# A change to a kernel

A Trainium2 kernel in Tile for eight cores. Each change is traced through the code before it is run; then its result is given, and at the end why.

## The inputs

From the reference program:

~~~python
D_MODEL = 1024
BATCH = 1
SEQ = 512
DEPTH = 2
HEAD_DIM = 64
EPS = 1e-6
NEG_INF = -1e30
GRID_W = 64
A_HEADS = 8
A_KV_HEADS = 2
A_GROUP = A_HEADS // A_KV_HEADS
Q_BLOCK = 128
ROPE_THETA = 10000.0
B_GROUPS = 3
B_HEADS_PER_GROUP = 4
B_HEADS = B_GROUPS * B_HEADS_PER_GROUP
B_WINDOWS = (128, 512, 2048)
B_DILATIONS = (1, 4, 16)
N_BUCKETS = 32
MAX_DISTANCE = 1024
C_HEADS = 8
C_HEAD_DIM = 64
C_INNER = C_HEADS * C_HEAD_DIM
C_GROUPS = 2
C_STATE = 128
C_CONV = 5
C_CHUNK = 128
A_Q = A_HEADS * HEAD_DIM
A_KV = A_KV_HEADS * HEAD_DIM
A_OUT = A_Q
B_QKV = B_HEADS * HEAD_DIM
B_OUT = B_HEADS_PER_GROUP * HEAD_DIM
C_BC = C_GROUPS * C_STATE
C_XBC = C_INNER + 2 * C_BC
N_BRANCH = 3
SPLIT_WIDTHS = (A_Q, A_KV, A_KV, A_OUT,
                B_QKV, B_QKV, B_QKV, B_OUT,
                C_INNER, C_INNER, C_BC, C_BC, C_HEADS, C_HEADS,
                N_BRANCH * D_MODEL)
D_IN_PROJ = sum(SPLIT_WIDTHS)
kernel_name = "hybrid_gated_parallel_encoder"
~~~

The reference program's inputs, by name, type and shape, before any split over the cores:

~~~text
x: bfloat16 [1, 512, 1024]
c: bfloat16 [1, 1024]
norm_w: bfloat16 [2, 1024]
w_ada: bfloat16 [2, 1024, 3072]
b_ada: bfloat16 [2, 3072]
w_in: bfloat16 [2, 1024, 8464]
b_gate: bfloat16 [2, 3072]
q_norm_a: bfloat16 [2, 64]
k_norm_a: bfloat16 [2, 64]
q_norm_b: bfloat16 [2, 64]
k_norm_b: bfloat16 [2, 64]
rel_bias: bfloat16 [32, 12]
conv_w: bfloat16 [2, 5, 1024]
conv_b: bfloat16 [2, 1024]
a_log: bfloat16 [2, 2, 8]
dt_bias: bfloat16 [2, 2, 8]
d_skip: bfloat16 [2, 8]
ssm_norm_w: bfloat16 [2, 512]
w_proj_a: bfloat16 [2, 512, 1024]
w_proj_b: bfloat16 [2, 256, 1024]
w_proj_c: bfloat16 [2, 512, 1024]
w_out: bfloat16 [2, 1024, 1024]
~~~

## The kernel

This version passes the check below. Parts that the changes do not touch are left out, as marked.

~~~python
import math
import numpy as np
import ml_dtypes
from concourse import mybir, bass
BF = mybir.dt.bfloat16
F32 = mybir.dt.float32
I32 = mybir.dt.int32
AF = mybir.ActivationFunctionType
ALU = mybir.AluOpType
AX = mybir.AxisListType
R8 = ("core_a", "core_b", "hbm")
GROUPS = [list(range(8))]
NPBF = ml_dtypes.bfloat16
EPS = 1e-6
def input_shard_spec():
    return {
        "x": (None, R8, None),
        "w_ada": (None, None, R8),
        "b_ada": (None, R8),
        "b_gate": (None, R8),
    }
def _t5_bucket(rel):
    nb, max_exact = 16, 8
    ret = np.where(rel > 0, nb, 0)
    n = np.abs(rel)
    nf = np.maximum(n, 1).astype(np.float32)
    large = max_exact + (
        np.log(nf / np.float32(max_exact)) / np.float32(math.log(1024 / max_exact)) * np.float32(nb - max_exact)
    ).astype(np.int32)
    large = np.minimum(large, nb - 1)
    return ret + np.where(n < max_exact, n, large)
def _consts():
# ... lines 33 to 61 left out
    rope = np.stack([cos, sin], 1).reshape(4, 128, 2, 64).transpose(1, 2, 0, 3)
# ... lines 63 to 71 left out
    sel = np.zeros((2, 260), np.float32)
# ... lines 73 to 77 left out
def kernel(tc, ins, outs):
    nc = tc.nc
    V, S, G, T = nc.vector, nc.scalar, nc.gpsimd, nc.tensor
    consts = {k: nc.inline_tensor(v, name="cst_" + k) for k, v in _consts().items()}
    pid = nc.sync.partition_id()
    c64 = pid * 64
    g64 = (pid & 4) * 16
    g128 = (pid & 4) * 32
# ... lines 86 to 92 left out
    with contextlib.ExitStack() as st:
        PC = st.enter_context(tc.sbuf_pool(name="const", bufs=1))
        PW = st.enter_context(tc.sbuf_pool(name="wts", bufs=1))
        PW1 = st.enter_context(tc.sbuf_pool(name="wts1", bufs=1))
        PB = st.enter_context(tc.sbuf_pool(name="work", bufs=1))
        PB2 = st.enter_context(tc.sbuf_pool(name="work2", bufs=2))
        PS = st.enter_context(tc.psum_pool(name="ps", bufs=1))
        DR = st.enter_context(tc.tile_pool(name="dr", bufs=1, space=bass.MemoryType.DRAM))
        def mm(shape=(128, 512), dt=F32):
            return PS.tile(list(shape), dt, name="mm", tag="mm", bufs=3)
        def pt(shape=(128, 512), dt=F32):
            return PS.tile(list(shape), dt, name="pt", tag="pt", bufs=2)
        def acc(shape=(128, 512), dt=F32):
            return PS.tile(list(shape), dt, name="acc", tag="acc", bufs=1)
        def sbig():
            return PS.tile([128, 1024], F32, name="sbig", tag="sbig", bufs=1)
        def cdma(name, shape, dt, eng=None):
            t = PC.tile(shape, dt, name="c_" + name)
            (eng or nc.scalar).dma_start(out=t[:], in_=consts[name][:, :])
            return t
        prm = PC.tile([80, 128], BF, name="prm")
# ... lines 114 to 116 left out
        mge, mle, ident, flip = (masks[:, i * 128:(i + 1) * 128] for i in range(4))
        xin = PB.tile([64, 1024], BF, name="xin", tag="g3")
        nc.sync.dma_start(out=xin[:], in_=ins["x"][0])
        nc.scalar.dma_start(out=prm[8:24, :], in_=ins["norm_w"].rearrange("l (k f) -> (l k) f", f=128))
        nc.scalar.dma_start(out=prm[24:30, :], in_=ins["b_ada"].rearrange("l (k f) -> (l k) f", f=128))
        wada = []
        for l in range(2):
            w = PB.tile([128, 8, 384], BF, name=f"wada{l}", tag=f"t{l}")
            wada.append(w)
        nc.sync.dma_start(out=wada[0][:], in_=ins["w_ada"][0].rearrange("(k p) n -> p k n", p=128))
        def load_win(l):
            w1 = PW.tile([128, 8, 336], BF, name="w1")
            w2 = PW.tile([128, 8, 448], BF, name="w2")
            wf = PW.tile([128, 8, 512], BF, name="wf")
            wm = PW.tile([128, 8, 384], BF, name="wm")
            def seg(dst, off, n):
                nc.sync.dma_start(
                    out=dst, in_=win[l, :, bass.ds(off, n)].rearrange("(k p) n -> p k n", p=128)
                )
            nc.sync.dma_start(
                out=w1[:, :, 320:336], in_=win[l, :, 5376:5392].rearrange("(k p) n -> p k n", p=128)
            )
            seg(w1[:, :, 0:64], c64, 64)
            seg(w1[:, :, 64:128], g64 + 512, 64)
            seg(w1[:, :, 128:192], h64 + 2048, 64)
            seg(w1[:, :, 192:256], g64 + 640, 64)
            seg(w1[:, :, 256:320], h64 + 2816, 64)
            seg(wf[:, :, 0:64], c64 + 3840, 64)
            seg(wf[:, :, 64:128], c64 + 4352, 64)
            seg(wf[:, :, 256:384], g128 + 4864, 128)
            seg(wf[:, :, 384:512], g128 + 5120, 128)
            for g in range(3):
                seg(w2[:, :, g * 64:g * 64 + 64], h64 + (1280 + 256 * g), 64)
            for g in range(1, 3):
                seg(w2[:, :, 128 + g * 64:192 + g * 64], h64 + (2048 + 256 * g), 64)
            for g in range(1, 3):
                seg(w2[:, :, 256 + g * 64:320 + g * 64], h64 + (2816 + 256 * g), 64)
            seg(wf[:, :, 128:192], c64 + 768, 64)
            seg(wf[:, :, 192:256], h64 + 3584, 64)
            seg(wm[:, :, :], pid * 384 + 5392, 384)
            return w1, w2, wf, wm
        def load_proj(l):
            wp = PW1.tile([128, 12, 1024], BF, name="wp")
            wo = PW1.tile([128, 8, 1024], BF, name="wo")
            for j in range(4):
# ... lines 162 to 165 left out
                src = ins["w_proj_b"][l].rearrange("(h j p) n -> j h p n", j=4, p=16)[j]
                for h in range(4):
                    for q in range(2):
                        o = h * 32 + q * 16
                        nc.sync.dma_start(out=wp[o:o + 16, 4 + j, :], in_=src[h])
# ... lines 171 to 174 left out
            for k in range(0, 8, 2):
# ... lines 176 to 180 left out
        W = {0: load_win(0)}
# ... lines 182 to 196 left out
        row = PC.tile([1, 266], BF, name="rowp")
        rowcb = PC.tile([1, 2, 3, 128], BF, name="rowcb")
# ... lines 199 to 208 left out
        identf = cdma("identf", [128, 128], F32)
        sel = cdma("sel", [2, 260], F32)
        ropec = cdma("rope", [128, 512], F32)
        onehot = cdma("onehot", [33, 1536], BF)
        tabs = PC.tile([33, 3], BF, name="tabs")
# ... lines 214 to 218 left out
        onesb = PC.tile([128, 512], BF, name="onesb")
        V.memset(onesb[:], 1.0)
        ones2 = PC.tile([2, 512], F32, name="ones2")
        V.memset(ones2[:], 1.0)
        nhalf = PC.tile([128, 64], F32, name="nhalf")
        V.memset(nhalf[:], -0.5)
        pT = pt((128, 80), BF)
        T.transpose(pT[:, 0:8], prm[0:8, :], ident[0:8, 0:8])
        cth = PC.tile([128, 8], F32, name="cth")
        S.activation(out=cth[:], in_=pT[:, 0:8], func=AF.Tanh, scale=0.5)
        cact = PC.tile([128, 8], BF, name="cact")
        V.scalar_tensor_tensor(out=cact[:], in0=cth[:], scalar=1.0, in1=pT[:, 0:8], op0=ALU.add, op1=ALU.mult)
        pT1 = pt((128, 80), BF)
        T.transpose(pT1[:, 0:30], prm[0:30, :], ident[0:30, 0:30])
        prmA = PC.tile([128, 30], F32, name="prmA")
        V.tensor_copy(prmA[:], pT1[:, 0:30])
        nw = prmA[:, 8:24].rearrange("p (l k) -> p l k", l=2)
        nc.sync.dma_start(out=wada[1][:], in_=ins["w_ada"][1].rearrange("(k p) n -> p k n", p=128))
        mods = PC.tile([128, 6], F32, name="mods")
        for l in range(2):
            pm = pt((128, 8))
            for j in range(3):
                for k in range(8):
                    T.matmul(pm[:, j:j + 1], lhsT=wada[l][:, k, j * 128:(j + 1) * 128], rhs=cact[:, k:k + 1],
                             start=(k == 0), stop=(k == 7))
            V.scalar_tensor_tensor(out=mods[:, 3 * l:3 * l + 3], in0=pm[:, 0:3], scalar=0.5,
                                   in1=prmA[:, 24 + 3 * l:27 + 3 * l], op0=ALU.mult, op1=ALU.add)
        def xchg(dst, src, **kw):
            with tc.collective(replica_groups=GROUPS, shared_outs=[dst], sems=1) as cc:
                inc = cc.remote_dma_broadcast_einops(dst, src, remote_sem=cc.sems[0], **kw)
                cc.wait_inc(cc.sems[0], inc, acquire=[dst])
        modg = PC.tile([128, 8, 6], F32, name="modg")
        xchg(modg[:], mods[:], repeat="R p f -> S p R f")
        mod = PC.tile([128, 2, 24], F32, name="mod")
        for l in range(2):
            V.tensor_copy(mod[:, l, :].rearrange("p (r j) -> p r j", j=3), modg[:, :, 3 * l:3 * l + 3])
        s1 = PC.tile([128, 2, 8], F32, name="s1")
        V.scalar_tensor_tensor(out=s1[:], in0=mod[:, :, 8:16], scalar=1.0, in1=nw, op0=ALU.add, op1=ALU.mult)
        hgate = PC.tile([128, 2, 8], F32, name="hgate")
        V.tensor_scalar(out=hgate[:], in0=mod[:, :, 16:24], scalar1=0.5, scalar2=None, op0=ALU.mult)
        xT = PB.tile([128, 8, 64], F32, name="xT")
        pX = pt((128, 8, 64), BF)
        for k in range(8):
            T.transpose(pX[:, k, :], xin[:, k * 128:(k + 1) * 128], ident[0:64, 0:64])
        V.tensor_copy(xT[:], pX[:])
        def rms_h(l):
            sq = PB.tile([128, 8, 64], BF, name="sqx")
            S.activation(out=sq[:], in_=xT[:], func=AF.Square)
            pr = pt((128, 64))
            for k in range(8):
                T.matmul(pr[:], lhsT=onesb[:, 0:128], rhs=sq[:, k, :], start=(k == 0), stop=(k == 7))
            ms = PB.tile([128, 64], F32, name="msx")
            V.tensor_scalar(out=ms[:], in0=pr[:], scalar1=1.0 / 1024, scalar2=EPS, op0=ALU.mult, op1=ALU.add)
            rs = PB.tile([128, 64], F32, name="rsx")
            G.tensor_tensor(out=rs[:], in0=ms[:], in1=nhalf[:, 0:64], op=ALU.pow)
            xn = PB.tile([128, 8, 64], F32, name="xn", tag="g1")
            V.tensor_tensor(out=xn[:], in0=xT[:], in1=rs[:].unsqueeze(1).to_broadcast([128, 8, 64]), op=ALU.mult)
            h = PB.tile([128, 8, 64], BF, name="hloc")
            for k in range(8):
                V.tensor_scalar(out=h[:, k, :], in0=xn[:, k, :], scalar1=s1[:, l, k:k + 1],
                                scalar2=mod[:, l, k:k + 1], op0=ALU.mult, op1=ALU.add)
            hall = PB.tile([128, 8, 512], BF, name="hall")
            xchg(hall[:], h[:], repeat="R p k t -> S p k (R t)")
            return hall
        hall = rms_h(0)
        pT2 = pt((128, 80), BF)
        T.transpose(pT2[:, 0:78], prm[0:78, :], ident[0:78, 0:78])
        prmT = PC.tile([128, 78], F32, name="prmT")
        V.tensor_copy(prmT[:], pT2[:, 0:78])
        bgh = PC.tile([128, 6], F32, name="bgh")
        V.tensor_scalar(out=bgh[:], in0=prmT[:, 30:36], scalar1=0.5, scalar2=None, op0=ALU.mult)
        wqkb = PC.tile([128, 2], F32, name="wqkb")
        V.scalar_tensor_tensor(out=wqkb[:], in0=prmT[:, 74:76], scalar=0.125, in1=prmT[:, 76:78], op0=ALU.mult, op1=ALU.mult)
        pb = mm((128, 266))
        T.matmul(pb[:], lhsT=onesb[0:1, 0:128], rhs=row[:], start=True, stop=True)
        rowb = PC.tile([128, 266], F32, name="rowb")
        V.tensor_copy(rowb[:], pb[:])
        aneg = PC.tile([128, 2, 2], F32, name="aneg")
        S.activation(out=aneg[:], in_=rowb[:, 0:4].rearrange("p (l d) -> p l d", l=2), func=AF.Exp)
        V.tensor_scalar(out=aneg[:], in0=aneg[:], scalar1=-1.0, scalar2=None, op0=ALU.mult)
        dskd = PC.tile([64, 2, 64], BF, name="dskd")
# ... lines 300 to 302 left out
        cdiag = PC.tile([128, 2, 3, 5, 128], BF, name="cdiag")
# ... lines 304 to 308 left out
        rct = PC.tile([128, 2, 4, 2, 64], BF, name="rct")
        rst = PC.tile([128, 2, 4, 2, 64], BF, name="rst")
        cosv = ropec[:, 0:256].rearrange("p (t f) -> p t f", t=4)
        sinv = ropec[:, 256:512].rearrange("p (t f) -> p t f", t=4)
        for l in range(2):
            for q in range(2):
                w = rowb[:, 10 + 128 * q + 64 * l:74 + 128 * q + 64 * l]
                ws = PB2.tile([128, 64], F32, name="ws")
                V.tensor_scalar(out=ws[:], in0=w, scalar1=(0.125 if q == 0 else 1.0), scalar2=None, op0=ALU.mult)
                G.tensor_tensor(out=rct[:, l, :, q, :], in0=cosv, in1=ws[:].unsqueeze(1).to_broadcast([128, 4, 64]), op=ALU.mult)
                wp_ = PB2.tile([128, 64], F32, name="wp_")
# ... lines 320 to 323 left out
        vsb = PC.tile([1, 1536], BF, name="vsb")
# ... lines 325 to 330 left out
        vdr = DR.tile([1, 1536], BF, name="vdr")
        nc.sync.dma_start(out=vdr[:], in_=vsb[:])
        bias = PC.tile([128, 2, 768], BF, name="biast")
        bw = PC.tile([128, 516], BF, name="bw")
        src = vdr[0:1, 0:1024]
# ... lines 336 to 342 left out
        W[1] = None
        xpad = PB.tile([64, 516], BF, name="xpad")
        bpad = PB.tile([128, 516], BF, name="bpad")
        cpad = PB.tile([128, 516], BF, name="cpad")
        for t_ in (xpad, bpad, cpad):
            V.memset(t_[:, 0:2], 0.0)
            V.memset(t_[:, 514:516], 0.0)
        yB = PB.tile([64, 512], BF, name="yB")
        V.memset(yB[:], 0.0)
        for l in range(2):
# ... lines 353 to 356 left out
            def rstd_small(ssq, n, tag):
                ms = PB2.tile([128, n], F32, name="ms" + tag)
                G.tensor_scalar(out=ms[:], in0=ssq, scalar1=1.0 / 64, scalar2=EPS, op0=ALU.mult, op1=ALU.add)
                rs = PB2.tile([128, n], F32, name="rs" + tag)
                G.tensor_tensor(out=rs[:], in0=ms[:], in1=nhalf[:, 0:n], op=ALU.pow)
                return rs
            qk = PB.tile([128, 4, 3, 64], BF, name="qk")
            vt = PB.tile([128, 4, 128], BF, name="vt")
            xdt = PB.tile([128, 4, 2], F32, name="xdt")
            for t in range(4):
# ... lines 367 to 369 left out
                sq = PB2.tile([128, 3, 64], F32, name="sqa")
                S.activation(out=sq[:], in_=ps[:, 0:192].rearrange("p (a f) -> p a f", a=3), func=AF.Square)
                ssq = PB2.tile([128, 3], F32, name="ssqa")
# ... lines 373 to 381 left out
            ab = PB.tile([128, 4, 2], F32, name="ab")
# ... lines 383 to 385 left out
            dt = PB.tile([128, 4, 2], F32, name="dt")
            V.scalar_tensor_tensor(out=dt[:], in0=xdt[:], scalar=0.0, in1=ab[:], op0=ALU.max, op1=ALU.add)
            aa = PB.tile([128, 4, 2], F32, name="aa")
# ... lines 389 to 392 left out
            csr = PB.tile([2, 512], F32, name="csr", tag="g2")
            V.tensor_tensor_scan(out=csr[:], data0=ones2[:], data1=pa[:], initial=0.0, op0=ALU.mult, op1=ALU.add)
            cs2 = PB.tile([2, 512], F32, name="cs2")
            V.scalar_tensor_tensor(out=cs2[:], in0=pa[:], scalar=sel[:, 256:257], in1=csr[:], op0=ALU.mult, op1=ALU.add)
            crf = PB.tile([128, 512], F32, name="crf")
            crb = PB.tile([128, 512], F32, name="crb")
# ... lines 399 to 407 left out
            ncf = PB.tile([128, 4], F32, name="ncf")
            cbx = PB.tile([128, 4], F32, name="cbx")
            V.tensor_scalar(out=ncf[:], in0=pct[:, :, 0], scalar1=-1.0, scalar2=None, op0=ALU.mult)
            V.tensor_copy(cbx[:], pct[:, :, 1])
            sz = PB.tile([64, 512], BF, name="sz")
            def fm(wsl, n=512):
                ps = mm()
                for k in range(8):
                    T.matmul(ps[0:wsl.shape[2], :], lhsT=wsl[:, k, :], rhs=hall[:, k, :], start=(k == 0), stop=(k == 7))
                return ps
            ps = fm(wf[:, :, 0:128])
            S.copy(out=xpad[:, 2:514], in_=ps[0:64, :])
            tz = PB.tile([128, 512], BF, name="tz")
# ... lines 421 to 426 left out
            def conv(src, a, np_, name):
                ps = mm()
                T.matmul(ps[0:np_, :], lhsT=rowcb[0:1, l, a, 0:np_], rhs=onesb[0:1, :], start=True, stop=False)
                for d in range(5):
                    T.matmul(ps[0:np_, :], lhsT=cdiag[0:np_, l, a, d, 0:np_], rhs=src[:, d:d + 512], start=False, stop=(d == 4))
                tt = PB2.tile([128, 512], F32, name="convt")
                S.activation(out=tt[0:np_, :], in_=ps[0:np_, :], func=AF.Tanh, scale=0.5)
                o = PB.tile([np_, 512], BF, name=name)
                V.scalar_tensor_tensor(out=o[:], in0=tt[0:np_, :], scalar=1.0, in1=ps[0:np_, :], op0=ALU.add, op1=ALU.mult)
                return o
# ... lines 437 to 439 left out
            qr = PB.tile([128, 4, 2, 64], BF, name="qr")
            rt = PB.tile([128, 4, 2, 64], BF, name="rt")
# ... lines 442 to 451 left out
            qaT = PB.tile([64, 512], BF, name="qaT")
            kaT = PB.tile([64, 512], BF, name="kaT")
            pq = pt((64, 2, 512), BF)
            for q in (1, 0):
                for t in range(4):
                    T.transpose(pq[:, q, t * 128:(t + 1) * 128], qr[:, t, q, :], ident)
            V.tensor_copy(kaT[:], pq[:, 1, :])
            S.copy(out=qaT[:], in_=pq[:, 0, :])
            tg = PB.tile([128, 512], BF, name="tg")
            ps = fm(wf[:, :, 128:256])
            S.activation(out=tg[:], in_=ps[:], func=AF.Tanh, scale=0.5)
            sga = PB.tile([64, 512], BF, name="sga")
            sgb = PB.tile([64, 512], BF, name="sgb")
            V.scalar_tensor_tensor(out=sga[:], in0=tg[0:64, :], scalar=1.0, in1=ps[0:64, :], op0=ALU.add, op1=ALU.mult)
            V.scalar_tensor_tensor(out=sgb[:], in0=tg[64:128, :], scalar=1.0, in1=ps[64:128, :], op0=ALU.add, op1=ALU.mult)
            hB = PB.tile([128, 8, 128, 2], BF, name="hB", tag="t0")
# ... lines 468 to 472 left out
            qkB = PB.tile([128, 2, 5, 64], BF, name="qkB")
            vB = PB.tile([128, 2, 2, 64], BF, name="vB")
            for e in range(2):
# ... lines 476 to 478 left out
                sq = PB2.tile([128, 5, 64], F32, name="sqb")
                S.activation(out=sq[:], in_=ps[:, 0:320].rearrange("p (a f) -> p a f", a=5), func=AF.Square)
                ssq = PB2.tile([128, 5], F32, name="ssqb")
# ... lines 482 to 486 left out
            kb0T = PB.tile([64, 512], BF, name="kb0T")
            qb0T = PB.tile([64, 256], BF, name="qb0T")
            kb12T = PB.tile([64, 512], BF, name="kb12T")
            qb12T = PB.tile([64, 512], BF, name="qb12T")
            pq = pt((64, 768), BF)
            for t in range(4):
                T.transpose(pq[:, t * 128:(t + 1) * 128], qk[:, t, 2, :], ident)
            for e in range(2):
                T.transpose(pq[:, 512 + e * 128:640 + e * 128], qkB[:, e, 0, :], ident)
            V.tensor_scalar(out=kb0T[:], in0=pq[:, 0:512], scalar1=wqkb[0:64, l:l + 1], scalar2=None, op0=ALU.mult)
            S.copy(out=qb0T[:], in_=pq[:, 512:768])
            pq = pt((64, 1024), BF)
            for g in range(2):
                for e in range(2):
                    o = g * 256 + e * 128
                    T.transpose(pq[:, o:o + 128], qkB[:, e, 3 + g, :], ident)
                    T.transpose(pq[:, 512 + o:640 + o], qkB[:, e, 1 + g, :], ident)
            V.tensor_scalar(out=kb12T[:], in0=pq[:, 0:512], scalar1=wqkb[0:64, l:l + 1], scalar2=None, op0=ALU.mult)
            S.copy(out=qb12T[:], in_=pq[:, 512:1024])
            def softmax_pv(s_ap, n, vblks, ydst):
                nm = PB2.tile([128, 1], F32, name="nm")
                V.tensor_reduce(out=nm[:], in_=s_ap, axis=AX.X, op=ALU.max, negate=True)
                P = PB2.tile([128, n], BF, name=f"P{n}")
                den = PB2.tile([128, 1], F32, name="den")
                S.activation(out=P[:], in_=s_ap, func=AF.Exp, bias=nm[:], accum_out=den[:])
                rd = PB2.tile([128, 1], F32, name="rd")
                V.reciprocal(out=rd[:], in_=den[:])
                dg = PB2.tile([128, 128], BF, name="dg")
                V.tensor_scalar(out=dg[:], in0=ident, scalar1=rd[:], scalar2=None, op0=ALU.mult)
                nb = n // 128
                PT = PB2.tile([128, n], BF, name=f"PT{n}")
                for b0 in range(0, nb, 4):
                    bn = min(4, nb - b0)
                    pp = pt()
                    for b in range(bn):
                        T.matmul(pp[:, b * 128:(b + 1) * 128], lhsT=P[:, (b0 + b) * 128:(b0 + b + 1) * 128], rhs=dg[:],
                                 start=True, stop=True)
                    S.copy(out=PT[:, b0 * 128:(b0 + bn) * 128], in_=pp[:, 0:bn * 128])
                for b in range(nb):
                    T.matmul(ydst, lhsT=vblks[b], rhs=PT[:, b * 128:(b + 1) * 128], start=(b == 0), stop=(b == nb - 1))
            yA = PB.tile([64, 512], BF, name="yA")
# ... lines 528 to 534 left out
            yag = PB.tile([128, 4, 64], BF, name="yag")
# ... lines 536 to 551 left out
            ybg = PB.tile([128, 4, 64], BF, name="ybg")
            xchg(ybg[:], yB[:], rearrange="R (j p) (S t) -> S (R p) j t", sizes={"p": 16, "t": 64})
            gt = PB.tile([128, 3, 512], BF, name="gt")
# ... lines 555 to 557 left out
            gg = PB.tile([128, 8, 3, 64], BF, name="gg")
            xchg(gg[:], gt[:], rearrange="R p j (S t) -> S p R j t", sizes={"t": 64})
            E = PB.tile([128, 2560], BF, name="E", tag="t1")
# ... lines 561 to 567 left out
            td = PB.tile([128, 4, 128], F32, name="td", tag="g3")
            V.tensor_tensor(out=td[:], in0=crf[:].rearrange("p (i l) -> p i l", i=4),
                            in1=ncf[:].unsqueeze(2).to_broadcast([128, 4, 128]), op=ALU.add)
            td2 = PB.tile([128, 4, 128], F32, name="td2", tag="g2")
# ... lines 572 to 574 left out
            ed = PB.tile([128, 4, 128], BF, name="ed")
            S.activation(out=ed[:], in_=td[:], func=AF.Exp)
            ds1 = PB.tile([128, 4, 128], BF, name="ds1")
            ds2 = PB.tile([128, 4, 128], BF, name="ds2")
# ... lines 579 to 587 left out
            xt = PB.tile([128, 4, 64], BF, name="xt")
            xf = PB.tile([128, 4, 64], BF, name="xf")
            xb = PB.tile([128, 4, 64], BF, name="xb")
            S.copy(out=xt[:], in_=px[:])
            dt8 = PB.tile([128, 4, 2], F32, name="dt8")
# ... lines 593 to 597 left out
            for i in range(4):
                ps = mm()
                T.matmul(ps[:], lhsT=b2[:, i * 128:(i + 1) * 128], rhs=c2[:], start=True, stop=True)
                M = PB2.tile([128, 512], BF, name="M")
# ... lines 602 to 608 left out
            yC = PB.tile([64, 512], BF, name="yC")
            V.tensor_tensor(out=yC[:], in0=py[:], in1=sz[:], op=ALU.mult)
            ycg = PB.tile([128, 4, 64], BF, name="ycg")
# ... lines 612 to 615 left out
            sqc = PB.tile([128, 4, 64], BF, name="sqc")
# ... lines 617 to 620 left out
            msc = PB.tile([128, 64], F32, name="msc")
            V.tensor_scalar(out=msc[:], in0=pr[:], scalar1=1.0 / 512, scalar2=4 * EPS, op0=ALU.mult, op1=ALU.add)
            rsc = PB.tile([128, 64], F32, name="rsc")
            G.tensor_tensor(out=rsc[:], in0=msc[:], in1=nhalf[:, 0:64], op=ALU.pow)
            gv = gg[:].rearrange("p r j t -> p (r j) t")
            gc = PB.tile([128, 8, 64], F32, name="gc", tag="g2")
# ... lines 627 to 629 left out
            for b, yg in enumerate((yag, ybg, ycg)):
# ... lines 631 to 635 left out
                m_ = PB.tile([128, 8, 64], BF, name=f"mrg{b}")
# ... lines 637 to 643 left out
            mg_ = PB.tile([128, 8, 64], BF, name="mgd")
# ... lines 645 to 650 left out
            go = PB.tile([128, 8, 64], F32, name="go", tag="g1")
# ... lines 652 to 655 left out
        xo = PB.tile([64, 1024], BF, name="xo", tag="g1")
        for hf in range(2):
            po = pt((64, 512))
            for k in range(4):
                T.transpose(po[:, k * 128:(k + 1) * 128], xT[:, hf * 4 + k, :], identf[:])
            (V.tensor_copy if hf == 0 else S.copy)(xo[:, hf * 512:(hf + 1) * 512], po[:])
        xall = PW1.tile([64, 8, 1024], BF, name="xall", tag="wp")
        xchg(xall[:], xo[:], repeat="R p f -> S p R f")
        nc.sync.dma_start(out=out[0].rearrange("(r t) f -> t r f", t=64), in_=xall[:])
~~~

## The check

Each version is built for the chip and then run in the instruction-level simulator with its race detector on. The run must end, and the outputs must be finite and agree with the reference within bounds. A version can fail by a data race, a semaphore race, a deadlock, NaN or inf, wrong values, a read of memory that it has not written, or a refusal by the build. The simulator fills memory that was never written with NaN and refuses most reads of bytes that still belong to an earlier tile. Tile gives a tile its slot at its first write; tiles of one tag take their slots in the order in which the code first writes them, while other ready work may be reordered; a deadlock over slots is found when the kernel is built.

## Change 1, to the kernel above

~~~diff
--- before.py
+++ after.py
@@ -3,6 +3,7 @@
 import ml_dtypes
 from concourse import mybir, bass
 BF = mybir.dt.bfloat16
+FH = mybir.dt.float16
 F32 = mybir.dt.float32
 I32 = mybir.dt.int32
 AF = mybir.ActivationFunctionType
@@ -69,6 +70,7 @@
     m[:, 3] = np.eye(128)[::-1]
     out["masks"] = m.reshape(128, 512).astype(NPBF)
     out["identf"] = np.eye(128, dtype=np.float32)
+    out["identh"] = np.eye(128, dtype=np.float16)
     sel = np.zeros((2, 260), np.float32)
     sel[0, 0:128] = 1.0
     sel[1, 128:256] = -1.0
@@ -115,16 +117,19 @@
         nc.sync.dma_start(out=prm[0:8, :], in_=ins["c"].rearrange("a (k f) -> (a k) f", f=128))
         masks = cdma("masks", [128, 512], BF)
         mge, mle, ident, flip = (masks[:, i * 128:(i + 1) * 128] for i in range(4))
-        xin = PB.tile([64, 1024], BF, name="xin", tag="g3")
-        nc.sync.dma_start(out=xin[:], in_=ins["x"][0])
-        nc.scalar.dma_start(out=prm[8:24, :], in_=ins["norm_w"].rearrange("l (k f) -> (l k) f", f=128))
-        nc.scalar.dma_start(out=prm[24:30, :], in_=ins["b_ada"].rearrange("l (k f) -> (l k) f", f=128))
         wada = []
         for l in range(2):
             w = PB.tile([128, 8, 384], BF, name=f"wada{l}", tag=f"t{l}")
             wada.append(w)
         nc.sync.dma_start(out=wada[0][:], in_=ins["w_ada"][0].rearrange("(k p) n -> p k n", p=128))
-        def load_win(l):
+        xin = PB.tile([64, 1024], BF, name="xin", tag="g3")
+        nc.scalar.dma_start(out=xin[:], in_=ins["x"][0])
+        nc.scalar.dma_start(out=prm[8:24, :], in_=ins["norm_w"].rearrange("l (k f) -> (l k) f", f=128))
+        nc.scalar.dma_start(out=prm[24:30, :], in_=ins["b_ada"].rearrange("l (k f) -> (l k) f", f=128))
+        epst = PC.tile([128, 2], F32, name="epst")
+        V.memset(epst[:, 0:1], EPS)
+        V.memset(epst[:, 1:2], 4 * EPS)
+        def load_win(l, gate=None):
             w1 = PW.tile([128, 8, 336], BF, name="w1")
             w2 = PW.tile([128, 8, 448], BF, name="w2")
             wf = PW.tile([128, 8, 512], BF, name="wf")
@@ -141,16 +146,20 @@
             seg(w1[:, :, 128:192], h64 + 2048, 64)
             seg(w1[:, :, 192:256], g64 + 640, 64)
             seg(w1[:, :, 256:320], h64 + 2816, 64)
-            seg(wf[:, :, 0:64], c64 + 3840, 64)
-            seg(wf[:, :, 64:128], c64 + 4352, 64)
-            seg(wf[:, :, 256:384], g128 + 4864, 128)
-            seg(wf[:, :, 384:512], g128 + 5120, 128)
+            if gate is not None:
+                V.tensor_copy(w2[0:1, 0, 0:448:64], gate.to_broadcast([1, 7]))
+                V.tensor_copy(wf[0:1, 0, 0:512:64], gate.to_broadcast([1, 8]))
+                V.tensor_copy(wm[0:1, 0, 0:1], gate)
             for g in range(3):
                 seg(w2[:, :, g * 64:g * 64 + 64], h64 + (1280 + 256 * g), 64)
             for g in range(1, 3):
                 seg(w2[:, :, 128 + g * 64:192 + g * 64], h64 + (2048 + 256 * g), 64)
             for g in range(1, 3):
                 seg(w2[:, :, 256 + g * 64:320 + g * 64], h64 + (2816 + 256 * g), 64)
+            seg(wf[:, :, 0:64], c64 + 3840, 64)
+            seg(wf[:, :, 64:128], c64 + 4352, 64)
+            seg(wf[:, :, 256:384], g128 + 4864, 128)
+            seg(wf[:, :, 384:512], g128 + 5120, 128)
             seg(wf[:, :, 128:192], c64 + 768, 64)
             seg(wf[:, :, 192:256], h64 + 3584, 64)
             seg(wm[:, :, :], pid * 384 + 5392, 384)
@@ -163,22 +172,93 @@
                     out=wp[:, j, :],
                     in_=ins["w_proj_a"][l].rearrange("(r j p) n -> j r p n", j=4, p=16)[j],
                 )
-                src = ins["w_proj_b"][l].rearrange("(h j p) n -> j h p n", j=4, p=16)[j]
-                for h in range(4):
-                    for q in range(2):
-                        o = h * 32 + q * 16
-                        nc.sync.dma_start(out=wp[o:o + 16, 4 + j, :], in_=src[h])
                 nc.sync.dma_start(
                     out=wp[:, 8 + j, :],
                     in_=ins["w_proj_c"][l].rearrange("(r j p) n -> j r p n", j=4, p=16)[j],
                 )
+            for q in range(8):
+                nc.sync.dma_start(
+                    out=wp[q * 16:q * 16 + 16, 4:8, :],
+                    in_=ins["w_proj_b"][l, (q // 2) * 64:(q // 2) * 64 + 64, :].rearrange("(j p) n -> p j n", p=16))
             for k in range(0, 8, 2):
                 nc.sync.dma_start(
                     out=wo[:, k:k + 2, :],
                     in_=ins["w_out"][l, k * 128:(k + 2) * 128, :].rearrange("(k p) n -> p k n", p=128),
                 )
             return wp, wo
-        W = {0: load_win(0)}
+        W = {}
+        stc = contextlib.ExitStack()
+        onesb = PC.tile([128, 512], BF, name="onesb")
+        V.memset(onesb[:], 1.0)
+        identf = cdma("identf", [128, 128], F32)
+        identh = cdma("identh", [128, 128], FH)
+        pT = pt((128, 80), BF)
+        T.transpose(pT[:, 0:8], prm[0:8, :], ident[0:8, 0:8])
+        cth = PC.tile([128, 8], F32, name="cth")
+        S.activation(out=cth[:], in_=pT[:, 0:8], func=AF.Tanh, scale=0.5)
+        cact = PC.tile([128, 8], BF, name="cact")
+        V.scalar_tensor_tensor(out=cact[:], in0=cth[:], scalar=1.0, in1=pT[:, 0:8], op0=ALU.add, op1=ALU.mult)
+        pT1 = pt((128, 80), BF)
+        T.transpose(pT1[:, 0:30], prm[0:30, :], ident[0:30, 0:30])
+        prmA = PC.tile([128, 30], F32, name="prmA")
+        V.tensor_copy(prmA[:], pT1[:, 0:30])
+        nw = prmA[:, 8:24].rearrange("p (l k) -> p l k", l=2)
+        modg = [PC.tile([128, 8, 3], F32, name=f"modg{l}") for l in range(2)]
+        halls = [PB.tile([128, 8, 512], FH, name=f"hall{l}") for l in range(2)]
+        ygs = [[PB.tile([128, 4, 64], BF, name=f"yg{b}{l}") for b in range(3)] for l in range(2)]
+        ggs = [PB.tile([128, 8, 3, 64], BF, name=f"gg{l}") for l in range(2)]
+        allbufs = modg + halls + ggs + [y for l in range(2) for y in ygs[l]]
+        cc = stc.enter_context(tc.collective(replica_groups=GROUPS, shared_outs=[t_[:] for t_ in allbufs], sems=len(allbufs)))
+        semi = iter(cc.sems)
+        def xchg(dst, src, **kw):
+            sem = next(semi)
+            inc = cc.remote_dma_broadcast_einops(dst, src, remote_sem=sem, **kw)
+            cc.wait_inc(sem, inc, acquire=[dst])
+        mod = PC.tile([128, 2, 24], F32, name="mod")
+        s1 = PC.tile([128, 2, 8], F32, name="s1")
+        hgate = PC.tile([128, 2, 8], F32, name="hgate")
+        def modulation(l):
+            pm = pt((128, 8))
+            for j in range(3):
+                for k in range(8):
+                    T.matmul(pm[:, j:j + 1], lhsT=wada[l][:, k, j * 128:(j + 1) * 128], rhs=cact[:, k:k + 1],
+                             start=(k == 0), stop=(k == 7))
+            mods = PC.tile([128, 3], F32, name=f"mods{l}")
+            V.scalar_tensor_tensor(out=mods[:], in0=pm[:, 0:3], scalar=0.5,
+                                   in1=prmA[:, 24 + 3 * l:27 + 3 * l], op0=ALU.mult, op1=ALU.add)
+            xchg(modg[l][:], mods[:], repeat="R p f -> S p R f")
+            m = mod[:, l, :]
+            V.tensor_copy(m.rearrange("p (r j) -> p r j", j=3), modg[l][:])
+            V.scalar_tensor_tensor(out=s1[:, l, :], in0=m[:, 8:16], scalar=1.0, in1=nw[:, l, :], op0=ALU.add, op1=ALU.mult)
+            V.tensor_scalar(out=hgate[:, l, :], in0=m[:, 16:24], scalar1=0.5, scalar2=None, op0=ALU.mult)
+        modulation(0)
+        xT = PB.tile([128, 8, 64], F32, name="xT")
+        pX = pt((128, 8, 64), BF)
+        for k in range(8):
+            T.transpose(pX[:, k, :], xin[:, k * 128:(k + 1) * 128], ident[0:64, 0:64])
+        V.tensor_copy(xT[:], pX[:])
+        def rms_h(l):
+            sq = PB.tile([128, 8, 64], BF, name="sqx")
+            S.preload_act_table_set("natural_log_exp_and_others")
+            S.activation(out=sq[:], in_=xT[:], func=AF.Square)
+            pr = pt((128, 64))
+            for k in range(8):
+                T.matmul(pr[:], lhsT=onesb[:, 0:128], rhs=sq[:, k, :], start=(k == 0), stop=(k == 7))
+            rs = PB.tile([128, 64], F32, name="rsx")
+            S.activation(out=rs[:], in_=pr[:], func=AF.Ln, scale=1.0 / 1024, bias=epst[:, 0:1])
+            S.activation(out=rs[:], in_=rs[:], func=AF.Exp, scale=-0.5)
+            xn = PB.tile([128, 8, 64], F32, name="xn", tag="g1")
+            V.tensor_tensor(out=xn[:], in0=xT[:], in1=rs[:].unsqueeze(1).to_broadcast([128, 8, 64]), op=ALU.mult)
+            h = PB.tile([128, 8, 64], FH, name="hloc")
+            for k in range(8):
+                V.tensor_scalar(out=h[:, k, :], in0=xn[:, k, :], scalar1=s1[:, l, k:k + 1],
+                                scalar2=mod[:, l, k:k + 1], op0=ALU.mult, op1=ALU.add)
+            hall = halls[l]
+            xchg(hall[:], h[:], repeat="R p k t -> S p k (R t)")
+            return hall
+        hall = rms_h(0)
+        W[0] = load_win(0, halls[0][0:1, 0, 0:1])
+        nc.sync.dma_start(out=wada[1][:], in_=ins["w_ada"][1].rearrange("(k p) n -> p k n", p=128))
         nc.scalar.dma_start(out=prm[30:36, :], in_=ins["b_gate"].rearrange("l (k f) -> (l k) f", f=128))
         spid = nc.scalar.partition_id()
         sg128 = (spid & 4) * 32
@@ -206,81 +286,19 @@
             nc.scalar.dma_start(out=rowcb[0:1, l, 0, 0:64], in_=ins["conv_b"][l:l + 1, bass.ds(spid * 64, 64)])
             nc.scalar.dma_start(out=rowcb[0:1, l, 1, :], in_=ins["conv_b"][l:l + 1, bass.ds(sg128 + 512, 128)])
             nc.scalar.dma_start(out=rowcb[0:1, l, 2, :], in_=ins["conv_b"][l:l + 1, bass.ds(sg128 + 768, 128)])
-        identf = cdma("identf", [128, 128], F32)
         sel = cdma("sel", [2, 260], F32)
-        ropec = cdma("rope", [128, 512], F32)
-        onehot = cdma("onehot", [33, 1536], BF)
+        ropec = PB.tile([128, 512], F32, name="ropec", tag="crf")
+        nc.scalar.dma_start(out=ropec[:], in_=consts["rope"][:, :])
+        onehot = PB.tile([33, 1536], BF, name="onehot", tag="gt")
+        nc.scalar.dma_start(out=onehot[:], in_=consts["onehot"][:, :])
         tabs = PC.tile([33, 3], BF, name="tabs")
         V.memset(tabs[:], -1e30)
         nc.scalar.dma_start(
             out=tabs[0:32, :],
             in_=ins["rel_bias"].rearrange("b (g h) -> b g h", g=3)[:, :, bass.ds(spid // 2, 1)].rearrange("b g h -> b (g h)"),
         )
-        onesb = PC.tile([128, 512], BF, name="onesb")
-        V.memset(onesb[:], 1.0)
         ones2 = PC.tile([2, 512], F32, name="ones2")
         V.memset(ones2[:], 1.0)
-        nhalf = PC.tile([128, 64], F32, name="nhalf")
-        V.memset(nhalf[:], -0.5)
-        pT = pt((128, 80), BF)
-        T.transpose(pT[:, 0:8], prm[0:8, :], ident[0:8, 0:8])
-        cth = PC.tile([128, 8], F32, name="cth")
-        S.activation(out=cth[:], in_=pT[:, 0:8], func=AF.Tanh, scale=0.5)
-        cact = PC.tile([128, 8], BF, name="cact")
-        V.scalar_tensor_tensor(out=cact[:], in0=cth[:], scalar=1.0, in1=pT[:, 0:8], op0=ALU.add, op1=ALU.mult)
-        pT1 = pt((128, 80), BF)
-        T.transpose(pT1[:, 0:30], prm[0:30, :], ident[0:30, 0:30])
-        prmA = PC.tile([128, 30], F32, name="prmA")
-        V.tensor_copy(prmA[:], pT1[:, 0:30])
-        nw = prmA[:, 8:24].rearrange("p (l k) -> p l k", l=2)
-        nc.sync.dma_start(out=wada[1][:], in_=ins["w_ada"][1].rearrange("(k p) n -> p k n", p=128))
-        mods = PC.tile([128, 6], F32, name="mods")
-        for l in range(2):
-            pm = pt((128, 8))
-            for j in range(3):
-                for k in range(8):
-                    T.matmul(pm[:, j:j + 1], lhsT=wada[l][:, k, j * 128:(j + 1) * 128], rhs=cact[:, k:k + 1],
-                             start=(k == 0), stop=(k == 7))
-            V.scalar_tensor_tensor(out=mods[:, 3 * l:3 * l + 3], in0=pm[:, 0:3], scalar=0.5,
-                                   in1=prmA[:, 24 + 3 * l:27 + 3 * l], op0=ALU.mult, op1=ALU.add)
-        def xchg(dst, src, **kw):
-            with tc.collective(replica_groups=GROUPS, shared_outs=[dst], sems=1) as cc:
-                inc = cc.remote_dma_broadcast_einops(dst, src, remote_sem=cc.sems[0], **kw)
-                cc.wait_inc(cc.sems[0], inc, acquire=[dst])
-        modg = PC.tile([128, 8, 6], F32, name="modg")
-        xchg(modg[:], mods[:], repeat="R p f -> S p R f")
-        mod = PC.tile([128, 2, 24], F32, name="mod")
-        for l in range(2):
-            V.tensor_copy(mod[:, l, :].rearrange("p (r j) -> p r j", j=3), modg[:, :, 3 * l:3 * l + 3])
-        s1 = PC.tile([128, 2, 8], F32, name="s1")
-        V.scalar_tensor_tensor(out=s1[:], in0=mod[:, :, 8:16], scalar=1.0, in1=nw, op0=ALU.add, op1=ALU.mult)
-        hgate = PC.tile([128, 2, 8], F32, name="hgate")
-        V.tensor_scalar(out=hgate[:], in0=mod[:, :, 16:24], scalar1=0.5, scalar2=None, op0=ALU.mult)
-        xT = PB.tile([128, 8, 64], F32, name="xT")
-        pX = pt((128, 8, 64), BF)
-        for k in range(8):
-            T.transpose(pX[:, k, :], xin[:, k * 128:(k + 1) * 128], ident[0:64, 0:64])
-        V.tensor_copy(xT[:], pX[:])
-        def rms_h(l):
-            sq = PB.tile([128, 8, 64], BF, name="sqx")
-            S.activation(out=sq[:], in_=xT[:], func=AF.Square)
-            pr = pt((128, 64))
-            for k in range(8):
-                T.matmul(pr[:], lhsT=onesb[:, 0:128], rhs=sq[:, k, :], start=(k == 0), stop=(k == 7))
-            ms = PB.tile([128, 64], F32, name="msx")
-            V.tensor_scalar(out=ms[:], in0=pr[:], scalar1=1.0 / 1024, scalar2=EPS, op0=ALU.mult, op1=ALU.add)
-            rs = PB.tile([128, 64], F32, name="rsx")
-            G.tensor_tensor(out=rs[:], in0=ms[:], in1=nhalf[:, 0:64], op=ALU.pow)
-            xn = PB.tile([128, 8, 64], F32, name="xn", tag="g1")
-            V.tensor_tensor(out=xn[:], in0=xT[:], in1=rs[:].unsqueeze(1).to_broadcast([128, 8, 64]), op=ALU.mult)
-            h = PB.tile([128, 8, 64], BF, name="hloc")
-            for k in range(8):
-                V.tensor_scalar(out=h[:, k, :], in0=xn[:, k, :], scalar1=s1[:, l, k:k + 1],
-                                scalar2=mod[:, l, k:k + 1], op0=ALU.mult, op1=ALU.add)
-            hall = PB.tile([128, 8, 512], BF, name="hall")
-            xchg(hall[:], h[:], repeat="R p k t -> S p k (R t)")
-            return hall
-        hall = rms_h(0)
         pT2 = pt((128, 80), BF)
         T.transpose(pT2[:, 0:78], prm[0:78, :], ident[0:78, 0:78])
         prmT = PC.tile([128, 78], F32, name="prmT")
@@ -306,8 +324,8 @@
                 for d in range(5):
                     i = 36 + 15 * l + 5 * a + d
                     G.tensor_scalar(out=cdiag[:, l, a, d, :], in0=ident, scalar1=prmT[:, i:i + 1], scalar2=None, op0=ALU.mult)
-        rct = PC.tile([128, 2, 4, 2, 64], BF, name="rct")
-        rst = PC.tile([128, 2, 4, 2, 64], BF, name="rst")
+        rct = PC.tile([128, 2, 4, 2, 64], FH, name="rct")
+        rst = PC.tile([128, 2, 4, 2, 64], FH, name="rst")
         cosv = ropec[:, 0:256].rearrange("p (t f) -> p t f", t=4)
         sinv = ropec[:, 256:512].rearrange("p (t f) -> p t f", t=4)
         for l in range(2):
@@ -321,7 +339,7 @@
                     V.tensor_copy(wp_[:].rearrange("p (h a f) -> p h a f", h=2, a=2)[:, :, pr_, :],
                                   ws[:].rearrange("p (h a f) -> p h a f", h=2, a=2)[:, :, 1 - pr_, :])
                 G.tensor_tensor(out=rst[:, l, :, q, :], in0=sinv, in1=wp_[:].unsqueeze(1).to_broadcast([128, 4, 64]), op=ALU.mult)
-        vsb = PC.tile([1, 1536], BF, name="vsb")
+        vsb = PB.tile([1, 1536], BF, name="vsb", tag="t0")
         for i, g in enumerate((0, 0, 1, 2)):
             n = 512 if i < 2 else 256
             o = (0, 512, 1024, 1280)[i]
@@ -355,12 +373,11 @@
             if l == 0:
                 W[1] = load_win(1)
             def rstd_small(ssq, n, tag):
-                ms = PB2.tile([128, n], F32, name="ms" + tag)
-                G.tensor_scalar(out=ms[:], in0=ssq, scalar1=1.0 / 64, scalar2=EPS, op0=ALU.mult, op1=ALU.add)
                 rs = PB2.tile([128, n], F32, name="rs" + tag)
-                G.tensor_tensor(out=rs[:], in0=ms[:], in1=nhalf[:, 0:n], op=ALU.pow)
+                S.activation(out=rs[:], in_=ssq, func=AF.Ln, scale=1.0 / 64, bias=epst[:, 0:1])
+                S.activation(out=rs[:], in_=rs[:], func=AF.Exp, scale=-0.5)
                 return rs
-            qk = PB.tile([128, 4, 3, 64], BF, name="qk")
+            qk = PB.tile([128, 4, 3, 64], FH, name="qk")
             vt = PB.tile([128, 4, 128], BF, name="vt")
             xdt = PB.tile([128, 4, 2], F32, name="xdt")
             for t in range(4):
@@ -394,7 +411,7 @@
             V.tensor_tensor_scan(out=csr[:], data0=ones2[:], data1=pa[:], initial=0.0, op0=ALU.mult, op1=ALU.add)
             cs2 = PB.tile([2, 512], F32, name="cs2")
             V.scalar_tensor_tensor(out=cs2[:], in0=pa[:], scalar=sel[:, 256:257], in1=csr[:], op0=ALU.mult, op1=ALU.add)
-            crf = PB.tile([128, 512], F32, name="crf")
+            crf = PB.tile([128, 512], F32, name="crf", tag="crf")
             crb = PB.tile([128, 512], F32, name="crb")
             pc_ = pt()
             T.matmul(pc_[:], lhsT=sel[:, 0:128], rhs=cs2[:], start=True, stop=True)
@@ -429,7 +446,7 @@
                 T.matmul(ps[0:np_, :], lhsT=rowcb[0:1, l, a, 0:np_], rhs=onesb[0:1, :], start=True, stop=False)
                 for d in range(5):
                     T.matmul(ps[0:np_, :], lhsT=cdiag[0:np_, l, a, d, 0:np_], rhs=src[:, d:d + 512], start=False, stop=(d == 4))
-                tt = PB2.tile([128, 512], F32, name="convt")
+                tt = PB2.tile([128, 512], BF, name="convt")
                 S.activation(out=tt[0:np_, :], in_=ps[0:np_, :], func=AF.Tanh, scale=0.5)
                 o = PB.tile([np_, 512], BF, name=name)
                 V.scalar_tensor_tensor(out=o[:], in0=tt[0:np_, :], scalar=1.0, in1=ps[0:np_, :], op0=ALU.add, op1=ALU.mult)
@@ -437,8 +454,8 @@
             x2 = conv(xpad, 0, 64, "x2")
             b2 = conv(bpad, 1, 128, "b2")
             c2 = conv(cpad, 2, 128, "c2")
-            qr = PB.tile([128, 4, 2, 64], BF, name="qr")
-            rt = PB.tile([128, 4, 2, 64], BF, name="rt")
+            qr = PB.tile([128, 4, 2, 64], FH, name="qr")
+            rt = PB.tile([128, 4, 2, 64], FH, name="rt")
             for t0 in (0, 2):
                 V.tensor_tensor(out=qr[:, t0:t0 + 2], in0=qk[:, t0:t0 + 2, 0:2, :], in1=rct[:, l, t0:t0 + 2], op=ALU.mult)
                 for pr_ in range(2):
@@ -449,12 +466,12 @@
                             in1=rst[:, l, t0:t0 + 2, q, :].rearrange("p t (h a f) -> p t h a f", h=2, a=2)[:, :, :, pr_, :],
                             op=ALU.mult)
                 V.tensor_tensor(out=qr[:, t0:t0 + 2], in0=qr[:, t0:t0 + 2], in1=rt[:, t0:t0 + 2], op=ALU.add)
-            qaT = PB.tile([64, 512], BF, name="qaT")
-            kaT = PB.tile([64, 512], BF, name="kaT")
-            pq = pt((64, 2, 512), BF)
+            qaT = PB.tile([64, 512], FH, name="qaT")
+            kaT = PB.tile([64, 512], FH, name="kaT")
+            pq = pt((64, 2, 512), FH)
             for q in (1, 0):
                 for t in range(4):
-                    T.transpose(pq[:, q, t * 128:(t + 1) * 128], qr[:, t, q, :], ident)
+                    T.transpose(pq[:, q, t * 128:(t + 1) * 128], qr[:, t, q, :], identh)
             V.tensor_copy(kaT[:], pq[:, 1, :])
             S.copy(out=qaT[:], in_=pq[:, 0, :])
             tg = PB.tile([128, 512], BF, name="tg")
@@ -464,13 +481,13 @@
             sgb = PB.tile([64, 512], BF, name="sgb")
             V.scalar_tensor_tensor(out=sga[:], in0=tg[0:64, :], scalar=1.0, in1=ps[0:64, :], op0=ALU.add, op1=ALU.mult)
             V.scalar_tensor_tensor(out=sgb[:], in0=tg[64:128, :], scalar=1.0, in1=ps[64:128, :], op0=ALU.add, op1=ALU.mult)
-            hB = PB.tile([128, 8, 128, 2], BF, name="hB", tag="t0")
+            hB = PB.tile([128, 8, 128, 2], FH, name="hB", tag="t0")
             hv = hall[:].bitcast(I32)
             for kh in range(2):
                 V.tensor_copy(
                     hB[:].rearrange("p k m o -> p k (m o)").bitcast(I32)[:, kh * 4:kh * 4 + 4, :],
                     hv[:, kh * 4:kh * 4 + 4, bass.ds(vj, 128, step=2)])
-            qkB = PB.tile([128, 2, 5, 64], BF, name="qkB")
+            qkB = PB.tile([128, 2, 5, 64], FH, name="qkB")
             vB = PB.tile([128, 2, 2, 64], BF, name="vB")
             for e in range(2):
                 ps = mm((128, 448))
@@ -484,23 +501,23 @@
                 S.copy(out=vB[:, e], in_=ps[:, 320:448].rearrange("p (a f) -> p a f", a=2))
                 V.tensor_tensor(out=qkB[:, e], in0=ps[:, 0:320].rearrange("p (a f) -> p a f", a=5),
                                 in1=rs[:].unsqueeze(2).to_broadcast([128, 5, 64]), op=ALU.mult)
-            kb0T = PB.tile([64, 512], BF, name="kb0T")
-            qb0T = PB.tile([64, 256], BF, name="qb0T")
-            kb12T = PB.tile([64, 512], BF, name="kb12T")
-            qb12T = PB.tile([64, 512], BF, name="qb12T")
-            pq = pt((64, 768), BF)
+            kb0T = PB.tile([64, 512], FH, name="kb0T")
+            qb0T = PB.tile([64, 256], FH, name="qb0T")
+            kb12T = PB.tile([64, 512], FH, name="kb12T")
+            qb12T = PB.tile([64, 512], FH, name="qb12T")
+            pq = pt((64, 768), FH)
             for t in range(4):
-                T.transpose(pq[:, t * 128:(t + 1) * 128], qk[:, t, 2, :], ident)
+                T.transpose(pq[:, t * 128:(t + 1) * 128], qk[:, t, 2, :], identh)
             for e in range(2):
-                T.transpose(pq[:, 512 + e * 128:640 + e * 128], qkB[:, e, 0, :], ident)
+                T.transpose(pq[:, 512 + e * 128:640 + e * 128], qkB[:, e, 0, :], identh)
             V.tensor_scalar(out=kb0T[:], in0=pq[:, 0:512], scalar1=wqkb[0:64, l:l + 1], scalar2=None, op0=ALU.mult)
             S.copy(out=qb0T[:], in_=pq[:, 512:768])
-            pq = pt((64, 1024), BF)
+            pq = pt((64, 1024), FH)
             for g in range(2):
                 for e in range(2):
                     o = g * 256 + e * 128
-                    T.transpose(pq[:, o:o + 128], qkB[:, e, 3 + g, :], ident)
-                    T.transpose(pq[:, 512 + o:640 + o], qkB[:, e, 1 + g, :], ident)
+                    T.transpose(pq[:, o:o + 128], qkB[:, e, 3 + g, :], identh)
+                    T.transpose(pq[:, 512 + o:640 + o], qkB[:, e, 1 + g, :], identh)
             V.tensor_scalar(out=kb12T[:], in0=pq[:, 0:512], scalar1=wqkb[0:64, l:l + 1], scalar2=None, op0=ALU.mult)
             S.copy(out=qb12T[:], in_=pq[:, 512:1024])
             def softmax_pv(s_ap, n, vblks, ydst):
@@ -532,7 +549,7 @@
                 softmax_pv(ps[:], 512, [vt[:, b, 0:64] for b in range(4)], py[:])
                 V.scalar_tensor_tensor(out=yA[:, t * 128:(t + 1) * 128], in0=py[:], scalar=0.5,
                                        in1=sga[:, t * 128:(t + 1) * 128], op0=ALU.mult, op1=ALU.mult)
-            yag = PB.tile([128, 4, 64], BF, name="yag")
+            yag, ybg, ycg = ygs[l]
             xchg(yag[:], yA[:], rearrange="R (j p) (S t) -> S (R p) j t", sizes={"p": 16, "t": 64})
             for e in range(2):
                 ps = sbig()
@@ -549,13 +566,14 @@
                            [vt[:, b, 64:128] for b in range(4)] + [vB[:, e, 0, :], vB[:, e, 1, :]], py[:])
                 V.scalar_tensor_tensor(out=yB[:, bass.ds(vj2 + e, 128, step=4)], in0=py[:], scalar=0.5,
                                        in1=sgb[:, bass.ds(vj2 + e, 128, step=4)], op0=ALU.mult, op1=ALU.mult)
-            ybg = PB.tile([128, 4, 64], BF, name="ybg")
             xchg(ybg[:], yB[:], rearrange="R (j p) (S t) -> S (R p) j t", sizes={"p": 16, "t": 64})
-            gt = PB.tile([128, 3, 512], BF, name="gt")
+            if l == 0:
+                modulation(1)
+            gt = PB.tile([128, 3, 512], BF, name="gt", tag="gt")
             for j in range(3):
                 ps = fm(wm[:, :, j * 128:(j + 1) * 128])
                 S.activation(out=gt[:, j, :], in_=ps[:], func=AF.Tanh, scale=0.5, bias=bgh[:, 3 * l + j:3 * l + j + 1])
-            gg = PB.tile([128, 8, 3, 64], BF, name="gg")
+            gg = ggs[l]
             xchg(gg[:], gt[:], rearrange="R p j (S t) -> S p R j t", sizes={"t": 64})
             E = PB.tile([128, 2560], BF, name="E", tag="t1")
             for i in range(4):
@@ -608,7 +626,6 @@
                 T.matmul(py[:, d0:d1], lhsT=xt[:, i, :], rhs=M[:, d0:d1], start=False, stop=(i == 3))
             yC = PB.tile([64, 512], BF, name="yC")
             V.tensor_tensor(out=yC[:], in0=py[:], in1=sz[:], op=ALU.mult)
-            ycg = PB.tile([128, 4, 64], BF, name="ycg")
             xchg(ycg[:], yC[:], rearrange="R (j p) (S t) -> S (R p) j t", sizes={"p": 16, "t": 64})
             for j in range(4):
                 G.tensor_scalar(out=wp[:, 8 + j, :], in0=wp[:, 8 + j, :], scalar1=prmT[:, 66 + 4 * l + j:67 + 4 * l + j],
@@ -618,10 +635,9 @@
             pr = pt((128, 64))
             for j in range(4):
                 T.matmul(pr[:], lhsT=onesb[:, 0:128], rhs=sqc[:, j, :], start=(j == 0), stop=(j == 3))
-            msc = PB.tile([128, 64], F32, name="msc")
-            V.tensor_scalar(out=msc[:], in0=pr[:], scalar1=1.0 / 512, scalar2=4 * EPS, op0=ALU.mult, op1=ALU.add)
             rsc = PB.tile([128, 64], F32, name="rsc")
-            G.tensor_tensor(out=rsc[:], in0=msc[:], in1=nhalf[:, 0:64], op=ALU.pow)
+            S.activation(out=rsc[:], in_=pr[:], func=AF.Ln, scale=1.0 / 512, bias=epst[:, 1:2])
+            S.activation(out=rsc[:], in_=rsc[:], func=AF.Exp, scale=-0.5)
             gv = gg[:].rearrange("p r j t -> p (r j) t")
             gc = PB.tile([128, 8, 64], F32, name="gc", tag="g2")
             V.scalar_tensor_tensor(out=gc[:], in0=gv[:, 16:24, :], scalar=1.0,
@@ -653,12 +669,15 @@
             V.tensor_tensor(out=xT[:], in0=xT[:], in1=go[:], op=ALU.add)
             if l == 0:
                 hall = rms_h(1)
-        xo = PB.tile([64, 1024], BF, name="xo", tag="g1")
-        for hf in range(2):
-            po = pt((64, 512))
-            for k in range(4):
-                T.transpose(po[:, k * 128:(k + 1) * 128], xT[:, hf * 4 + k, :], identf[:])
-            (V.tensor_copy if hf == 0 else S.copy)(xo[:, hf * 512:(hf + 1) * 512], po[:])
-        xall = PW1.tile([64, 8, 1024], BF, name="xall", tag="wp")
-        xchg(xall[:], xo[:], repeat="R p f -> S p R f")
-        nc.sync.dma_start(out=out[0].rearrange("(r t) f -> t r f", t=64), in_=xall[:])
+        stc.close()
+        xall = PW1.tile([64, 2, 8, 512], BF, name="xall", tag="wp")
+        xo = PB.tile([64, 2, 512], BF, name="xo", tag="g1")
+        with tc.collective(replica_groups=GROUPS, shared_outs=[xall[:]], sems=2) as c2:
+            for hf in range(2):
+                po = pt((64, 512))
+                for k in range(4):
+                    T.transpose(po[:, k * 128:(k + 1) * 128], xT[:, hf * 4 + k, :], identf[:])
+                (V.tensor_copy if hf == 0 else S.copy)(xo[:, hf, :], po[:])
+                inc = c2.remote_dma_broadcast_einops(xall[:, hf], xo[:, hf, :], remote_sem=c2.sems[hf], repeat="R p f -> S p R f")
+                c2.wait_inc(c2.sems[hf], inc, acquire=[xall[:, hf]])
+                nc.sync.dma_start(out=out[0, :, hf * 512:(hf + 1) * 512].rearrange("(r t) f -> t r f", t=64), in_=xall[:, hf])
~~~

### Trace

1. Hunks in order.
 - `FH` and the `identh` constant (128 fp16, 256 B per partition) are added.
 - `xin` moves to the scalar queue, behind the `wada` tiles in the text. `epst` [128,2] is new.
 - `load_win` gains `gate`, with V copies into `w2`, `wf` and `wm`; the four first `wf` segments move later.
 - `load_proj` packs `w_proj_b` into 8 DMAs.
 - The prologue moves up. One long collective with 12 buffers replaces one collective per exchange; modulation is per layer. `rms_h` uses Ln and Exp, and `hall` is fp16 and per layer.
 - `ropec` shares tag `crf`, `onehot` shares `gt`, `vsb` shares `t0`. `nhalf` is gone.
 - `rct`, `rst`, `qk`, `qr`, `rt`, `qaT`, `kaT`, `hB`, `qkB`, `kb*`, `qb*` become fp16. `convt` becomes bf16.
 - `yag/ybg/ycg` and `gg` come from the shared lists. `modulation(1)` is called in layer 0.
 - The tail uses a second collective in two halves.

2. Semaphore count. `allbufs` holds 2 `modg` + 2 `halls` + 2 `ggs` + 6 `ygs` = 12, so `sems=12`. Calls before `stc.close()`: `modulation(0)`, `rms_h(0)`; layer 0: yag, ybg, `modulation(1)`, gg, ycg, `rms_h(1)`; layer 1: yag, ybg, gg, ycg. That is 2 + 6 + 4 = 12. Each `next(semi)` yields a fresh semaphore, met by one broadcast and one wait, and all cores run the same text in the same order. No semaphore is used twice.

3. Can a peer overwrite a buffer still being read? Previously each exchange had its own collective. Now each destination is written once per run: `hall0` is read in layer 0, `hall1` receives the next values, and `yg{b}{l}` and `gg{l}` are separate. The names differ, so the default tags differ. No second write exists.

4. Sources. `yA` and `yB` are rewritten in layer 1 after being broadcast in layer 0. The collective that closed after each exchange is gone. The remote receive wait concerns arriving data, not the outgoing read. The broadcast is however an instruction with `src` as its operand, and Tile orders later writers after a tile's readers. That covers `yB`, `gt`, `hloc` and `yC` alike. Printed lines do not show how the broadcast records local completion, so a small risk stays.

5. Gate. `gate` is `halls[0][0:1, 0, 0:1]`, shape [1,1]. `w2[0:1,0,0:448:64]` has 7 columns: 0, 64, ..., 384; `wf` has 8: 0..448; `wm` has 1. Are all the gate values overwritten? `w2` segments: g=0,1,2 give 0–192; 128+64=192 to 256 and 256–320; 256+64=320–384 and 384–448. `wf`: 0–64, 64–128, 256–384, 384–512, 128–192, 192–256. `wm`: 0–384. Every column is reloaded, and each DMA follows the V copy as write after write. The hall exchange does not need these weights, so the gate closes no cycle.

6. `w_proj_b`. Old: rows `h*64 + j*16 + p` go to partition `h*32 + q*16 + p`, column block `4+j`. New: `q` runs 0..7, rows `(q//2)*64 + j*16 + p` to partition `q*16+p`, block `4+j`. For q=0, rows 0–63 to partitions 0–15; for q=5, rows 128–191 to 80–95; q=7 gives 192–255 to 112–127. With q = 2h+q' the two are equal.

7. Tag order for bufs=1.
 - `t0`: wada0, vsb, hB, hB. `wada[0]` is last read by `modulation(0)`, ahead of vsb; `vsb` is last seen feeding `vdr`, ahead of `hB`.
 - `t1`: wada1, E, E. The last reader of `wada[1]` is `modulation(1)`, called after the ybg exchange and before `E`. If it had stood after `E`, slots might lock; it does not.
 - `crf`: ropec, read for `rct/rst`, then crf twice. `gt`: onehot, then gt twice; its readers lie among left-out `vsb` lines in the prologue.
 - `g1`: xn, go, xn, go, xo.
 Each occupant's visible readers precede the next occupant.

8. `load_win(1)` takes `gate=None`, so no V copy is added there. Its DMAs need the layer 0 slots of `w1`, `w2`, `wf`, `wm`; these release after their own layer 0 readers, none of which waits on a layer 1 weight. The new text order of `w2` before `wf` concerns different tags.

9. Does space grow too far? Added: one hall 8192, ygs 1536, gg 3072, identh 256. Removed: ropec 2048, onehot 3072, vsb 3072, convt 2×1024, nhalf 256, msx and msc 512, small `ms`. Net growth is about 2 KiB. The visible tiles add to roughly 185 KiB, well short of about 208 KiB. PSUM tags are unchanged: 3+2+1+2 = 8 banks.

10. Norm path. Old: (sum/1024 + EPS)^-0.5. New: `exp(-0.5*ln(scale*x + bias))` with `epst[:, 0:1]` = EPS, and `epst[:, 1:2]` = 4·EPS for `rsc` at 1/512. Both columns are memset before use. Arguments stay positive. On a table load, the Trainium skill says that ln and exp share `natural_log_exp_and_others`, the named set, and gives exp a measured error near 165 ULP, far below bf16 rounding. In-place Ln then Exp on `rs` is ordered by Tile.

11. fp16 operands. Transposes: `pq` FH, inputs FH, `identh` FH; a PE transpose writes the input dtype uncast, so types agree, and every 128-column run is even and aligned. `pq` of (64,1024) FH fills 2048 B, one bank. The integer view of `hall` and `hB` is still two elements per word. `hall` fp16 meets bf16 weights in `fm`; the Trainium skill does not forbid that mix. The scores use FH against FH. Values are normalised, so fp16 range suffices, and precision improves.

12. `identh` is passed bare: `cdma` ends `return t`, so it is a tile, whereas `ident` was a slice of `masks` and the old code writes `identf[:]`. Would the builder refuse a tile in place of an access pattern? No printed line decides it. The tile names its full [128,128] area, the operand that is wanted. It stays the main open point, along with `S.preload_act_table_set`, whose existence is likewise not shown.

13. Modulation per layer: `modg[l]` [128,8,3] to `m` as `(r j)` with 8×3=24 columns, as before; `nw[:, l, :]` is [128,8]. `s1[:, 1, :]` is written by `modulation(1)` before `rms_h(1)` reads it. `nhalf`'s printed readers are all gone.

14. Tail. `xall` [64,2,8,512] is 16 KiB in the 24 KiB `wp` slot. Half 0 uses `sems[0]`, half 1 `sems[1]`; `xall[:, hf]` is [64,8,512]. The output DMA of half 0 reads bytes disjoint from the writes of half 1. Rebinding `c2` comes after the conv tile's last use. Columns 0–511 and 512–1023 are both written.

15. Weighing. Counts, tags, shapes and layouts close. The riskiest new access is the long collective's buffers, closed by one write per buffer and one semaphore per exchange. What remains is a builder refusal over bare `identh` or mixed operand types, then an unseen source-reuse race. The forecast is a pass.

Verdict before the run: it passes the check (chance of passing: 68 in 100).

### Result

The version passed the check.

## Why change 1 passed

A near version read memory that it had not written, or went out of bounds:

~~~text
concourse.bass_interp.WorkerFailure: Worker process crashed during simulation: 1 (exit code 1), 2 (exit code 1), 3 (exit code 1), 4 (exit code 1), 5 (exit code 1), 6 (exit code 1), 7 (exit code 1), 8 (exit code 1)
Worker 1 raised RuntimeError: Attempt to read data for sbuf tensor s1_165 (id: 31) accessed memory that's uninitialized
(The other workers' errors are in this exception's `raised`, and on stderr.)
~~~

From that version to this one:

~~~diff
--- before.py
+++ after.py
@@ -568,4 +568,6 @@
                                        in1=sgb[:, bass.ds(vj2 + e, 128, step=4)], op0=ALU.mult, op1=ALU.mult)
             xchg(ybg[:], yB[:], rearrange="R (j p) (S t) -> S (R p) j t", sizes={"p": 16, "t": 64})
+            if l == 0:
+                modulation(1)
             gt = PB.tile([128, 3, 512], BF, name="gt", tag="gt")
             for j in range(3):
~~~

The change turns the modulation from one loop over both layers into `modulation(l)`, and each call fills only its own slice: `V.scalar_tensor_tensor(out=s1[:, l, :], ...)`, and likewise `mod[:, l, :]` and `hgate[:, l, :]`. The prologue calls `modulation(0)` only. At the end of layer 0, `hall = rms_h(1)` reads `scalar1=s1[:, l, k:k + 1]` and `scalar2=mod[:, l, k:k + 1]` with l = 1. The lines that make those bytes exist are `if l == 0:` and `modulation(1)`, between the `ybg` exchange and `gt`.

The near version differs only by lacking these two lines. Its message, "sbuf tensor s1_165 ... accessed memory that's uninitialized", names the tensor. The reader is likely the `rms_h(1)` tensor_scalar, the only printed reader of that slice. The rule is the check's own: a version can fail by a read of memory that it has not written.

The position holds too. `wada[1]` has tag `t1`, which `E` takes later, and the call reads it before `E` is written. The call's exchange takes its own semaphore: 12 sends meet 12 semaphores, and `acquire=[dst]` makes the copy from `modg[l]` wait for the count.

On a chip. No chip run of this version is shown, and a pass in the simulator leaves that open.

The trace in hindsight. The forecast was right. Step 13 decided it: "`s1[:, 1, :]` is written by `modulation(1)` before `rms_h(1)` reads it". Steps 2 and 7 support it with the semaphore count and the place before `E`. Step 15 ranks the long collective as riskiest instead.

Step 9 is false in "roughly 185 KiB, well short of about 208 KiB". The printed tiles, with `P` and `PT` at 512 and at 768 (six value blocks), add to about 203 KiB, so the margin is narrow. Its net growth of 2 KiB recounts.

The pass settles, for build and simulator, bare `identh` and `S.preload_act_table_set` of step 12, the fp16 by bf16 matmul of step 11 and the source reuse of step 4. Step 7 rested partly on left-out readers of `onehot`.

To carry over. When a loop that set up every layer becomes a per-layer call, check for each layer slice that a call writes it before its first read, and that the call stands before its input tile's slot passes to another tile.
